# A change to a kernel

A Trainium2 kernel in raw Bass. Each change is traced through the code before it is run; then its result is given, and at the end why.

## The inputs

From the reference program:

~~~python
D_MODEL = 1024
BATCH = 1
SEQ = 1024
DEPTH = 1
DEC_BATCH = 8
DEC_SEQ = 16
PAST_LEN = 128
CHUNK = 64
MIX_WIDTH = D_MODEL
RMS_EPS = 1e-6
R_HEAD_DIM = 64
R_WIDTH = MIX_WIDTH // 2
R_HEADS = R_WIDTH // R_HEAD_DIM
R_DECAY_LORA = 64
R_AAA_LORA = 64
R_GATE_LORA = 160
P_RWKV = 3 * R_WIDTH + R_DECAY_LORA + R_AAA_LORA + R_GATE_LORA
R_SPLITS = (R_WIDTH, 2 * R_WIDTH, 3 * R_WIDTH, 3 * R_WIDTH + R_DECAY_LORA,
            3 * R_WIDTH + R_DECAY_LORA + R_AAA_LORA)
LN_X_EPS = 64e-5
L2_EPS = 1e-12
A_HEAD_DIM = 64
A_WIDTH = MIX_WIDTH - R_WIDTH
A_HEADS = A_WIDTH // A_HEAD_DIM
A_KV_HEADS = 2
A_GROUP = A_HEADS // A_KV_HEADS
A_KV_WIDTH = A_KV_HEADS * A_HEAD_DIM
A_SCALE = A_HEAD_DIM ** -0.5
WINDOW = 128
W_CHUNKS = WINDOW // CHUNK
BAND = (W_CHUNKS + 1) * CHUNK
P_TOTAL = P_RWKV + A_WIDTH + 2 * A_KV_WIDTH
PEER_HEADS = 8
PEER_QDIM = 256
PEER_HALF = PEER_QDIM // 2
N_KEYS = 128
N_EXPERTS = N_KEYS * N_KEYS
PEER_TOPK = 16
PEER_BLOCK = 256
~~~

The reference program's inputs, by name, type and shape:

~~~text
x_prompt: float32 [1, 1024, 1024]
x_sample: float32 [8, 16, 1024]
state_rwkv_shift: float32 [1, 8, 1, 1824]
state_rwkv_wkv: float32 [1, 8, 8, 64, 64]
cache_swa_k: float32 [1, 8, 128, 2, 64]
cache_swa_v: float32 [1, 8, 128, 2, 64]
norm_mix_g: float32 [1, 1024]
w_in: float32 [1, 1024, 2592]
rwkv_mu: float32 [1, 1824]
rwkv_w0: float32 [1, 512]
rwkv_w2: float32 [1, 64, 512]
rwkv_a0: float32 [1, 512]
rwkv_a2: float32 [1, 64, 512]
rwkv_g2: float32 [1, 160, 512]
rwkv_k_k: float32 [1, 512]
rwkv_k_a: float32 [1, 512]
rwkv_r_k: float32 [1, 8, 64]
rwkv_ln_w: float32 [1, 512]
rwkv_ln_b: float32 [1, 512]
attn_sinks: float32 [1, 8]
attn_out_g: float32 [1, 512]
w_out: float32 [1, 1024, 1024]
norm_ffn_g: float32 [1, 1024]
peer_w_q: float32 [1, 1024, 2048]
peer_key1: float32 [1, 128, 128]
peer_key2: float32 [1, 128, 128]
peer_down: float32 [1, 16384, 1024]
peer_up: float32 [1, 16384, 1024]
norm_final_g: float32 [1024]
~~~

## The kernel

This version passes the check below. Parts that the changes do not touch are left out, as marked.

~~~python
import math
from contextlib import ExitStack
import numpy as np
import concourse.bass as bass
from concourse import mybir
F32 = mybir.dt.float32
U32 = mybir.dt.uint32
ALU = mybir.AluOpType
ACT = mybir.ActivationFunctionType
AX = mybir.AxisListType
P = 128
D = 1024
SEQ = 1024
SAMPLES, STEPS = 8, 16
TOKENS = SEQ + SAMPLES * STEPS
TILES = TOKENS // P
PROMPT_TILES = SEQ // P
HEADS, HD = 8, 64
RW = HEADS * HD
LORA = 64
GLORA = 160
# ... lines 22 to 25 left out
PAIRS = HEADS // 2
# ... lines 27 to 33 left out
TOPK = 16
SLOTS = 8 * TOPK
TRI_I, TRI_X, TRI_S, IND, MASK2, MASKN, RC_COLS = 0, 128, 256, 384, 392, 648, 776
RKC, LNW, LNB, OUTG, SINK = 0, RW, 2 * RW, 3 * RW, 4 * RW
# ... lines 38 to 45 stand in the diff
    def __init__(self, ctx, nc, name, per=1, first=None):
        self.sem, self.per, self.first = ctx.enter_context(nc.semaphore(name)), per, first or per
    def due(self, t, k):
        return k if isinstance(t, int) and t == 0 else t * self.per + (self.first - self.per + k)
    def of(self, t):
# ... lines 51 to 64 left out
def row(vec):
    return vec.rearrange("(a n) -> a n", a=1)
def project(nc, A, C):
    with ExitStack() as ctx:
        def sb(name, shape, dt=F32):
            return ctx.enter_context(nc.sbuf_tensor("pj_" + name, shape, dt))
        def signal(name, per=1):
# ... lines 72 to 74 left out
        ident = sb("ident_a", [P, P])
# ... lines 76 to 103 left out
            sp.dma_start(ident[:, :], A["ident"]).then_inc(const_loaded.sem, 16)
# ... lines 105 to 192 left out
        def _(pe):
# ... lines 194 to 229 left out
            products(TILES - 2, 1, TILES // 2 - 1)
# ... lines 231 to 253 stand in the diff
    for last, slots, on_vector in STAGES:
        for m in range(first, last + 1):
            upto.append(round(done + slots * (m - first + 1) / (last - first + 1)))
            share[m] = on_vector
        first, done = last + 1, done + slots
# ... lines 259 to 266 left out
SLOTS_UPTO, ON_VECTOR = stage_tables()
HALF = SLOTS // 2
ON_PE = [s for s in range(SLOTS) if s not in ON_VECTOR]
class Experts:
    def __init__(self, *work, first, last):
        self.work, self.first, self.last, self.mark, self.done = work, first, last, BEGIN - 1, [0] * len(work)
    def upto(self, mark, table=SLOTS_UPTO):
        while self.mark < mark:
            self.mark += 1
            if self.mark == BEGIN:
                self.first()
            for n, (run, lag) in enumerate(self.work):
                end = table[max(0, min(self.mark - lag, len(table) - 1))]
                if end > self.done[n]:
                    run(range(self.done[n], end))
                    self.done[n] = end
# ... lines 283 to 292 left out
        self.ahead, self.experts, self.mark = ahead, experts, 0
    def upto(self, mark):
        while self.mark < mark:
            self.mark += 1
            if self.ahead and self.mark < BEGIN:
                self.ahead.upto(MARKS + self.mark)
            if self.ahead and self.mark == BEGIN:
                self.ahead.finish()
            self.experts.upto(self.mark)
class Alone:
    def upto(self, mark):
        pass
def constants(nc, ctx):
    sb = lambda name, shape: ctx.enter_context(nc.sbuf_tensor("cn_" + name, shape, F32))
    return {
        "ident": sb("ident", [P, P]),
        "ident2": sb("ident2", [P, HD]),
        "rc": sb("rc", [P, RC_COLS]),
        "bc": sb("bc", [P, BC_COLS]),
        "w2a2": sb("w2a2", [P, 2 * RW]),
# ... lines 313 to 321 stand in the diff
             (C["w2a2"][0:LORA, 0:RW], A["w2"]), (C["w2a2"][LORA:P, RW:], A["a2"]),
             (C["g2a"][:, :], A["g2"][0:P, :]), (C["g2b"][0:GLORA - P, :], A["g2"][P:GLORA, :]),
# ... lines 324 to 357 stand in the diff
        bk = sb("bk", [P, 2, RW])
        arT = sb("arT", [P, PAIRS, 2 * P])
        bkT = sb("bkT", [P, 2, PAIRS, P])
# ... lines 361 to 367 stand in the diff
        expert = sb("expert", [P, SLOTS], U32)
        stat = sb("stat", [P, 4])
        def part(buf, at, shape):
            names = "abcd"[:len(buf.shape) - 1]
            flat = buf[tuple([slice(None)] * len(buf.shape))]
            if len(buf.shape) > 2:
                flat = flat.rearrange(f"p {' '.join(names)} -> p ({' '.join(names)})")
            n = math.prod(shape)
            flat = flat[:, at:at + n]
            if len(shape) == 2:
                flat = flat.rearrange("p (a b) -> p a b", b=shape[1])
            if len(shape) == 3:
                flat = flat.rearrange("p (a b c) -> p a b c", b=shape[1], c=shape[2])
            return flat
# ... lines 382 to 384 left out
        X = part(p_cur, 0, (HEADS, P))
        rpT = part(p_cur, HEADS * P, (PAIRS, P))
# ... lines 387 to 393 stand in the diff
        aT = part(arT, 0, (KC, P))
        wring = [part(buf, at, (D,)) for buf, at in ((ex, 0), (ex, D), (fac, 0), (fac, D), (p_cur, 0), (xs, 0))]
# ... lines 396 to 403 left out
        ps = ctx.enter_context(nc.psum_tensor("mx_ps", [P, 8, 512], F32))
        bank = lambda n: ps[:, n, :]
# ... lines 406 to 408 left out
        GB = (0, 1, 4, 5)
# ... lines 410 to 413 left out
        tile_end = flag("mix_tile_end", 3, 4)
# ... lines 415 to 421 left out
        xs_ready = flag("xs_ready")
# ... lines 423 to 432 stand in the diff
        kk_norm = flag("kk_norm")
        factors = flag("factors", 5)
# ... lines 435 to 452 left out
        gh_out = flag("gh_out", 4, SAMPLES)
        g_ready = flag("g_ready", 4, SAMPLES)
# ... lines 455 to 461 stand in the diff
        gn_std = flag("gn_std")
        y_done = flag("y_done")
# ... lines 464 to 494 left out
        sexp = flag("sexp")
# ... lines 496 to 502 stand in the diff
        coefs = flag("coefs", SLOTS)
        diags = flag("diags", len(ON_PE))
        pe_used = flag("pe_used", len(ON_PE))
        dve_used = flag("dve_used", len(ON_VECTOR))
        ssq2_ready = flag("ssq2_ready")
# ... lines 508 to 513 stand in the diff
            sample = m["sample"]
# ... lines 515 to 518 left out
            for dst, name in ((mu, "mu"), (kac, "k_a")):
                sp.dma_start(dst, row(A[name]).to_broadcast([P, A[name].shape[0]])).then_inc(vec_in.sem, 16)
            if sample:
                sp.wait_ge(prev_in.sem, prev_in.due(t, 16))
                sp.dma_start(xs[0:P:STEPS, :], A["state_shift"]).then_inc(prev_fix.sem, 16)
                for b in range(SAMPLES):
                    sp.dma_start(m["kv"][:, b, 0:P], A["cache_k"][b]).then_inc(kv_in2.sem, 16)
# ... lines 526 to 535 stand in the diff
                             .rearrange("(n p) c -> p n c", p=P)).then_inc(kv_in.sem, 16)
                sp.dma_start(m["amask"][:, :], A["mask_prompt"][bass.ds(src, P), :]).then_inc(mask_in.sem, 16)
        def mix_scalar(act, t, m, slots):
            sample, nk, width = m["sample"], m["nk"], m["width"]
            blocks = lambda ap, n: ap.rearrange("p (a n) -> p a n", n=n)
            if not sample:
                act.wait_ge(tile_end.sem, tile_end.due(t, 0))
# ... lines 543 to 554 left out
            act.wait_ge(kk_ss.sem, kk_ss.due(t, 1))
# ... lines 556 to 563 stand in the diff
            act.activation(ex[:, 2, :], bank(5), ACT.Exp, scale=-1.0).then_inc(exps_ready.sem, 1)
            act.activation(ex[:, 0, :], bank(5), ACT.Exp).then_inc(exps_ready.sem, 1)
            act.activation(ex[:, 3, :], bank(0), ACT.Exp).then_inc(exps_ready.sem, 1)
            act.activation(pc[:, :, :], blocks(ps[:, 1, 0:32], 8), ACT.Exp).then_inc(exps_ready.sem, 1)
            slots.upto(7)
            for n, dst in enumerate((arT[:, :, 0:P], arT[:, :, P:2 * P], bT, kT)):
                act.wait_ge(facT_out.sem, facT_out.due(t, n + 1))
                act.activation(dst, blocks(bank(2 + n), P), ACT.Copy).then_inc(facT_ready.sem, 1)
# ... lines 572 to 577 left out
            for i in range(m["applied"] - 1):
# ... lines 579 to 582 left out
                ins = act.activation(pwT[:, i % 2, :, :], blocks(banks(2, 2), P), ACT.Copy)
                if i < m["applied"] - 2:
                    ins = act.activation(pw[:, (i + 1) % 2, :, :], blocks(banks(4, 2), P), ACT.Copy)
                ins.then_inc(sq_ready.sem, 1)
            slots.upto(17)
            act.wait_ge(y0_out.sem, y0_out.due(t, 1))
            act.activation(y[:, :], bank(3), ACT.Copy).then_inc(y0_ready.sem, 1)
            for n in range(m["maps"]):
                slots.upto(18 + n)
                if n >= 4:
# ... lines 593 to 602 stand in the diff
            slots.upto(28)
            act.wait_ge(qkT_out.sem, qkT_out.due(t, 1))
            act.activation(qT[:, :, :], blocks(bank(1), P), ACT.Copy)
            act.activation(m["keyT"], banks(m["kt_bank"], 3)[:, 0:nk * P], ACT.Copy).then_inc(qkT_ready.sem, 1)
# ... lines 607 to 621 left out
        def mix_vector(dve, t, m, slots):
            link = Link(dve, dve_link, t)
            sample, nk, width = m["sample"], m["nk"], m["width"]
            B = lambda c, n: bc[:, c:c + n]
            h3 = lambda ap: ap.rearrange("p (h c) -> p h c", c=HD)
            blocks = lambda ap, n: ap.rearrange("p (a n) -> p a n", n=n)
            per_head = lambda ap: ap.unsqueeze(2).to_broadcast([P, HEADS, HD])
            r, k, vv = (xs[:, n * RW:(n + 1) * RW] for n in range(3))
# ... lines 630 to 636 left out
            link(dve.tensor_tensor(xs[:, :], xs[:, :], mu, ALU.mult))
# ... lines 638 to 668 stand in the diff
                if sample:
                    link(dve.tensor_tensor(bk[:, n, :], f[:, :], ex[:, 3, :], ALU.mult))
                    dve.tensor_scalar(m["bk_odd"][:, n, :], bk[:, n, :], m["rowm"][:, 1:2], None, ALU.mult)
                    ins = dve.tensor_scalar(bk[:, n, :], bk[:, n, :], m["rowm"][:, 0:1], None, ALU.mult)
                else:
                    ins = dve.tensor_tensor(bk[:, n, :], f[:, :], ex[:, 3, :], ALU.mult)
            ins.then_inc(factors.sem, 1)
# ... lines 676 to 691 left out
            for i in range(m["applied"]):
# ... lines 693 to 696 left out
                dve.tensor_tensor(X, X, blocks(banks(0, 2), P), ALU.add).then_inc(x_ready.sem, 1)
            slots.upto(17)
            dve.wait_ge(rp_out.sem, rp_out.due(t, 1))
            ins = dve.tensor_tensor(rpT, blocks(bank(2), P), arT[:, :, P:2 * P], ALU.add)
            if sample:
                link(ins)
                cm = lambda e: m["colm"][:, e, :].unsqueeze(1).to_broadcast([P, PAIRS, P])
# ... lines 704 to 725 stand in the diff
            for n in range(m["maps"]):
                slots.upto(22 + n)
                next_state(n)
# ... lines 729 to 752 stand in the diff
                slots.upto(29 + h)
# ... lines 754 to 756 left out
                link(dve.tensor_tensor(m["sc"][d], bank(m["sc_bank"][d])[:, 0:width],
                                       m["amask"][:, :], ALU.add))
                link(dve.tensor_reduce(ast[:, 0, h:h + 1], m["sc"][d], AX.X, ALU.max))
# ... lines 760 to 764 left out
            dve.tensor_tensor(ast[:, 4, :], B(SINK, HEADS), ast[:, 1, :], ALU.subtract).then_inc(sink_in.sem, 1)
            dve.wait_ge(sink_exp.sem, sink_exp.due(t, 1))
            link(dve.tensor_tensor(ast[:, 5, :], ast[:, 3, :], ast[:, 4, :], ALU.add))
# ... lines 768 to 775 stand in the diff
            dve.wait_ge(o_std.sem, o_std.due(t, 1))
            link(dve.reciprocal(ast[:, 7, :], ast[:, 6, :]))
            link(dve.tensor_tensor(h3(y[:, :]), h3(y[:, :]), per_head(ast[:, 7, :]), ALU.mult))
            dve.tensor_tensor(cat[:, RW:D], y[:, :], B(OUTG, RW), ALU.mult).then_inc(cat_ready.sem, 1)
            link.close()
        def mix_tensor(pe, t, m, slots):
            sample, nk, width = m["sample"], m["nk"], m["width"]
            half = lambda o: slice(o * HD, (o + 1) * HD)
            if not sample:
                pe.wait_ge(tile_end.sem, tile_end.due(t, 0))
            pe.matmul(bank(4), ones(KK_ROW), g2b[KK_ROW:KK_ROW + 1, :], start=True, stop=True,
                      tile_position=(KK_ROW, 0)).then_inc(kkc_out.sem, 1)
# ... lines 788 to 791 left out
            pe.transpose(ps[0:GLORA - P, 0, 2 * P:3 * P], lora[:, 2 * P:], ident[:, :]).then_inc(loraT_out.sem, 1)
            slots.upto(3)
            pe.wait_ge(loraT_ready.sem, loraT_ready.due(t, 1))
            for n, at in enumerate((W0_ROW, A0_ROW)):
                pe.matmul(bank(1 + n), loraT[:, 0:P], w2a2[:, n * RW:(n + 1) * RW], start=True, stop=False)
# ... lines 797 to 806 stand in the diff
            pe.matmul(bank(0), rc[:, TRI_S:TRI_S + P], sa[:, 0, :], start=True, stop=True)
            for q in range(PAIRS):
                last = pe.matmul(ps[:, 1, 8 * q:8 * q + 8], sa[:, 0, q * P:(q + 1) * P], rc[:, IND:IND + 8],
# ... lines 810 to 816 stand in the diff
                for q in range(PAIRS):
# ... lines 818 to 881 left out
            def transition(n):
                b = n % 4
                factor = m["bk_odd"] if n >= 4 else bk
                rows = slice(32 * b, 32 * b + 32)
                for h in range(HEADS):
# ... lines 887 to 895 left out
                    last = pe.matmul(ps[half(o), GB[b], 256 + q * HD:256 + (q + 1) * HD], kappa, value,
                                     start=False, stop=True, tile_position=tp)
# ... lines 898 to 913 stand in the diff
                rows = slice(32 * b, 32 * b + 32)
                pe.wait_ge(g_ready.sem, g_ready.due(t, n + 1))
                pe.wait_ge(h_ready.sem, h_ready.due(t, n + 1))
                if sample:
                    if n == 0:
                        pe.wait_ge(s_loaded.sem, 32 * SAMPLES)
                    if n >= 2:
                        pe.wait_ge(s_ready.sem, s_ready.due(t, n - 1))
# ... lines 922 to 930 stand in the diff
            slots.upto(28)
            pe.wait_ge(kv_in.sem, kv_in.due(t, 16))
# ... lines 933 to 938 stand in the diff
                last = pe.transpose(ps[:, m["kt_bank"] + n // 4, (n % 4) * P:(n % 4 + 1) * P],
                                    m["kv"][:, n, 0:P], ident[:, :])
            last.then_inc(qkT_out.sem, 1)
            def scores(h):
# ... lines 943 to 946 left out
                if sample:
                    for j in range(4):
                        pe.matmul(ps[32 * j:32 * j + 32, out, 0:2 * P], qT[half(g), h % 4, 32 * j:32 * j + 32],
                                  m["keyT"][half(g), 2 * j * P:(2 * j + 2) * P], start=True, stop=True,
                                  tile_position=(g * HD, 32 * j))
# ... lines 952 to 1157 left out
        with ExitStack() as own:
            def sb1(name, shape):
# ... lines 1160 to 1166 stand in the diff
                "column": lambda n: 2 * (n % 4) + n // 4,
                "kv": sb1("kv", [P, NK, 256]), "amask": sb1("amask", [P, 3 * P]), "keyT": keyT_s[:, :],
# ... lines 1169 to 1175 stand in the diff
            def _(sp):
                sp.dma_start(m["rowm"][:, :], A["rowm"]).then_inc(consts.sem, 16)
# ... lines 1178 to 1187 left out
                for dst, src in copies:
                    sp.dma_start(dst, src).then_inc(copied.sem, 16)
# ... lines 1190 to 1196 stand in the diff
                sp.wait_ge(copied.sem, 16 * len(copies))
            @block.scalar
            def _(act):
                mix_scalar(act, 0, m, none)
                route_scalar(act, 0, none)
            @block.vector
# ... lines 1203 to 1209 stand in the diff
            @block.tensor
# ... lines 1211 to 1214 left out
        with ExitStack() as own:
            def sb2(name, shape, dt=F32):
                return own.enter_context(nc.sbuf_tensor("ex_" + name, shape, dt))
            two = lambda buf, at: [part(buf, at + n * 2 * P, (2 * P,)) for n in range(2)]
# ... lines 1219 to 1237 stand in the diff
            def experts_gpsimd(pool, t):
                pool.wait_ge(handed.sem, handed.due(t, 1)).then_inc(row_free.sem, 1)
# ... lines 1240 to 1253 stand in the diff
                        act.wait_ge(dotted.sem, dotted.due(t, s + 1))
# ... lines 1255 to 1259 left out
                    for s in slots:
                        if s in ON_PE:
                            n = ON_PE.index(s)
                            act.wait_ge(coefs.sem, coefs.due(t, s + 1))
                            act.wait_ge(pe_used.sem, pe_used.due(t, n + 1))
                            act.activation(diag[:, n % DIAGS, :], ident[:, :], ACT.Copy, scale=coef[:, s:s + 1])\
                               .then_inc(diags.sem, 1)
                def last():
                    act.wait_ge(ssq2_ready.sem, ssq2_ready.due(t, 1))
                    act.activation(stat[:, 3:4], stat[:, 3:4], ACT.Sqrt).then_inc(std2_ready.sem, 1)
                return Experts((coefficients, 0), first=lambda: None, last=last)
            def experts_tensor(pe, t):
# ... lines 1272 to 1279 stand in the diff
                                                 start=n == 0, stop=n == len(ON_PE) - 1)
                            last.then_inc(pe_used.sem, 1)
                return Experts((add, ADD_LAG), first=lambda: None, last=lambda: None)
            def hand_over(dve, t):
# ... lines 1284 to 1291 stand in the diff
                    dve.tensor_copy(x2c[:, :], x2[:, :]).then_inc(end_link.sem, 1)
# ... lines 1293 to 1307 stand in the diff
                                                     in1=x2c[:, :], op0=ALU.mult, op1=ALU.add)\
                               .then_inc(dve_used.sem, 1)
                def last():
                    link = Link(dve, end_link, t)
                    link.n = 1
                    dve.wait_ge(dve_used.sem, dve_used.due(t, len(ON_VECTOR) + VECTOR_CREDIT))
                    dve.wait_ge(pe_used.sem, pe_used.due(t, len(ON_PE) + DIAGS))
# ... lines 1315 to 1318 left out
                       .then_inc(ssq2_ready.sem, 1)
# ... lines 1320 to 1326 stand in the diff
                return Experts((dots, 0), (add, ADD_LAG), first=first, last=last)
            block = own.enter_context(nc.Block())
            T = PROMPT_TILES
            @block.sync
            def _(sp):
                sp.sem_inc(y_stored.sem, 16)
                sp.dma_start(rc[:, :], A["rc"][0]).then_inc(late_consts.sem, 16)
                sp.wait_ge(late_consts.sem, 16)
                sp.sem_inc(tile_end.sem, 1)
# ... lines 1336 to 1347 stand in the diff
            @block.gpsimd
# ... lines 1349 to 1352 left out
            def _(act):
                act.sem_inc(tile_end.sem, 1)
                ahead = None
                for t in range(T):
                    experts = experts_scalar(act, t)
# ... lines 1358 to 1403 left out
        C = constants(nc, ctx)
# ... lines 1405 to 1409 left out
    rc = np.zeros((2, P, RC_COLS), np.float32)
    decay = np.float32(-math.exp(-0.5))
    for v, c in enumerate((32, STEPS)):
        same = tok // c == col // c
# ... lines 1414 to 1468 left out
    A = {name: nc.dram_tensor(name, x.shape, F32, kind="ExternalInput").ap() for name, x in arrays.items()}
# ... lines 1470 to 1479 left out
~~~

## The check

Each version is built for the chip and then run in the instruction-level simulator with its race detector on. The run must end, and the outputs must be finite and agree with the reference within bounds. A version can fail by a data race, a semaphore race, a deadlock, NaN or inf, wrong values, a read of memory that it has not written, or a refusal by the build. The simulator fills memory that was never written with NaN and refuses most reads of bytes that still belong to an earlier tile.

## Change 1, to the kernel above

~~~diff
--- before.py
+++ after.py
@@ -38,8 +38,8 @@
 BC_COLS = 4 * RW + HEADS
 NEG = -1e30
 W0_ROW, A0_ROW, KK_ROW = 32, 64, 96
-DVE_LINKS = 55
-DVE_LINKS_SAMPLE = 58
+DVE_LINKS = 56
+DVE_LINKS_SAMPLE = 63
 ROUTE_LINKS = 43
 END_LINKS = 5
 class Signal:
@@ -231,23 +231,23 @@
             products(TILES - 1, 0, TILES // 2)
 CAND = [(0, 1, 16), (1, 1, 8), (2, 1, 5), (3, 1, 4), (4, 1, 3), (5, 3, 2), (8, 8, 1)]
 NCAND = sum(n * m for _, n, m in CAND)
-RING = 8
+RING = 11
 DIAGS = 8
 VECTOR_CREDIT = 8
 WRING = 6
 MARKS = 71
 BEGIN, END = 6, MARKS + 4
-STAGES = ((7, 3, 0.3),
-          (16, 21, 0.5),
-          (25, 18, 0.4),
-          (28, 7, 0.1),
-          (38, 22, 0.3),
-          (42, 7, 0.7),
-          (48, 11, 0.8),
-          (59, 16, 0.0),
-          (67, 12, 0.0),
-          (71, 2, 0.3),
-          (END, 9, 0.3))
+STAGES = ((6, 2, 0.5), (7, 4, 0.5),
+          (16, 19, 0.4),
+          (25, 16, 0.4),
+          (28, 7, 0.2),
+          (38, 21, 0.3),
+          (42, 5, 0.7),
+          (48, 9, 0.8),
+          (59, 17, 0.0),
+          (67, 13, 0.0),
+          (71, 4, 0.3),
+          (MARKS + 1, 1, 0.5), (MARKS + 2, 0, 0.5), (MARKS + 3, 5, 0.5), (END, 5, 0.5))
 ADD_LAG = 1
 def stage_tables():
     upto, share, first, done = [0] * BEGIN, {}, BEGIN, 0
@@ -313,9 +313,8 @@
         "g2a": sb("g2a", [P, RW]),
         "g2b": sb("g2b", [P, RW]),
         "keysT": sb("keysT", [P, 2, P]),
-        "gain_final": sb("gain_final", [P, D]),
         "iota": sb("iota", [P, NCAND]),
-        "G": sb("G", [P, 4, PAIRS, P]), "H": sb("H", [P, 4, PAIRS, P]),
+        "G": sb("G", [P, 4, PAIRS, HD]), "H": sb("H", [P, 4, PAIRS, HD]),
     }
 def constant_loads(A, C):
     loads = [(C["ident"][:, :], A["ident"]), (C["ident2"][:, :], A["ident2"]), (C["rc"][:, :], A["rc"][1]),
@@ -324,34 +323,27 @@
              (C["g2b"][W0_ROW:W0_ROW + 1, :], row(A["w0"])), (C["g2b"][A0_ROW:A0_ROW + 1, :], row(A["a0"])),
              (C["g2b"][KK_ROW:KK_ROW + 1, :], row(A["k_k"])),
              (C["keysT"][:, 0, :], A["key1T"]), (C["keysT"][:, 1, :], A["key2T"]),
-             (C["gain_final"][:, :], row(A["norm_final"]).to_broadcast([P, D])),
              (C["iota"][:, :], row(A["iota"]).to_broadcast([P, NCAND]))]
     for name, at, n in (("r_k", RKC, RW), ("ln_w", LNW, RW), ("ln_b", LNB, RW), ("out_g", OUTG, RW),
                         ("sinks", SINK, HEADS)):
         loads.append((C["bc"][:, at:at + n], row(A[name]).to_broadcast([P, n])))
     return loads
 def constant_zeros(C):
-    return (C["w2a2"][0:LORA, RW:], C["w2a2"][LORA:P, 0:RW], C["G"][:, :, :, :], C["H"][:, :, :, :])
+    return (C["w2a2"][0:LORA, RW:], C["w2a2"][LORA:P, 0:RW])
 def mix_and_route(nc, A, C):
     with ExitStack() as ctx:
         def sb(name, shape, dt=F32):
             return ctx.enter_context(nc.sbuf_tensor("mx_" + name, shape, dt))
         def flag(name, per=1, first=None):
             return Signal(ctx, nc, name, per, first)
-        ident, ident2, rc, bc, w2a2, g2a, g2b, keysT, gain_f, iota, G, H = (C[n] for n in (
-            "ident", "ident2", "rc", "bc", "w2a2", "g2a", "g2b", "keysT", "gain_final", "iota", "G", "H"))
+        ident, ident2, rc, bc, w2a2, g2a, g2b, keysT, iota, G, H = (C[n] for n in (
+            "ident", "ident2", "rc", "bc", "w2a2", "g2a", "g2b", "keysT", "iota", "G", "H"))
         p_cur = sb("p_cur", [P, P_TOTAL])
         xs = sb("xs", [P, P_RWKV])
-        lora = sb("lora", [P, 2 * LORA + GLORA])
         loraT = sb("loraT", [P, 3 * P])
         sa = sb("sa", [P, 2, RW])
-        gate_r = sb("gate_r", [P, RW])
         ex = sb("ex", [P, 4, RW])
         pc = sb("pc", [P, PAIRS, 8])
-        kk = sb("kk", [P, RW])
-        k2 = sb("k2", [P, RW])
-        work = sb("work", [P, RW])
-        work2 = sb("work2", [P, RW])
         small = sb("small", [P, 8, HEADS])
         bonus = sb("bonus", [P, HEADS])
         fac = sb("fac", [P, 4, RW])
@@ -361,7 +353,7 @@
         pqb = sb("pqb", [P, 2, PAIRS, 2 * P])
         pqk = sb("pqk", [P, 2, PAIRS, 2 * P])
         y = sb("y", [P, RW])
-        S = sb("S", [P, PAIRS, P])
+        S = sb("S", [P, PAIRS, HD])
         ast = sb("ast", [P, 8, HEADS])
         best = sb("best", [P, 8, TOPK])
         gate = sb("gate", [P, 8, TOPK])
@@ -387,7 +379,9 @@
         mu = part(ex, 0, (P_RWKV,))
         kac = part(arT, 0, (RW,))
         cat = part(sa, 0, (D,))
-        qT = part(kk, 0, (PAIRS, P))
+        kk, k2, work2, work = (part(pqb, n * RW, (RW,)) for n in range(4))
+        qT = part(pqb, 2 * RW, (PAIRS, P))
+        lora = part(fac, 0, (2 * LORA + GLORA,))
         big = part(pqb, 0, (16, P))
         gain = part(pqb, 0, (D,))
         s12 = part(pqk, 0, (16, P))
@@ -423,10 +417,10 @@
         lora_in = flag("lora_in")
         loraT_out = flag("loraT_out")
         loraT_ready = flag("loraT_ready")
-        lora_out = flag("lora_out", 2)
+        lora_out = flag("lora_out")
         kkc_out = flag("kkc_out")
         sig_ready = flag("sig_ready")
-        gate_ready = flag("gate_ready")
+        gate_out = flag("gate_out")
         cum_done = flag("cum_done")
         exps_ready = flag("exps_ready", 5)
         kk_ss = flag("kk_ss")
@@ -455,7 +449,6 @@
         h_ready = flag("h_ready", 4, SAMPLES)
         st_out = flag("st_out", 4, SAMPLES)
         s_ready = flag("s_ready", 4, SAMPLES)
-        s_zeroed = flag("s_zeroed")
         s_loaded = flag("s_loaded")
         s_stored = flag("s_stored")
         gn_var = flag("gn_var")
@@ -496,7 +489,7 @@
         route_link = flag("route_dve_link", ROUTE_LINKS)
         passed = flag("dve_passed")
         handed = flag("handed", 2)
-        row_in = [flag(f"row_in{r}", 16 * len(range(r, SLOTS, RING))) for r in range(RING)]
+        row_in = [flag(f"row_in{r}", 16) for r in range(RING)]
         row_free = flag("row_free")
         dotted = flag("dotted", SLOTS)
         gelued = flag("gelued", SLOTS)
@@ -508,6 +501,7 @@
         std2_ready = flag("std2_ready")
         y_ready = flag("y_ready")
         y_stored = flag("y_stored", 16)
+        gain_f_in = flag("gain_f_in", 16)
         end_link = flag("end_dve_link", END_LINKS)
         proj = A["proj"]
         def mix_sync(sp, t, m, src):
@@ -526,10 +520,9 @@
                     sp.dma_start(m["kv"][:, b, P:2 * P], A["cache_v"][b]).then_inc(kv_in2.sem, 16)
                 sp.dma_start(m["kv"][:, SAMPLES, :], proj[bass.ds(P + src, P), K0:P_TOTAL]).then_inc(kv_in.sem, 16)
                 sp.dma_start(m["amask"][:, :], A["mask_sample"]).then_inc(mask_in.sem, 16)
-                sp.wait_ge(s_zeroed.sem, 1)
                 for b in range(SAMPLES):
                     for o in range(2):
-                        sp.dma_start(m["S"](b)[o * HD:(o + 1) * HD, :, o * HD:(o + 1) * HD],
+                        sp.dma_start(m["S"](b)[o * HD:(o + 1) * HD, :, :],
                                      A["state_wkvT"][b, o]).then_inc(s_loaded.sem, 16)
             else:
                 sp.dma_start(m["kv"][:, :, :], proj[bass.ds(src, 2 * P), K0:P_TOTAL]
@@ -556,8 +549,6 @@
             act.activation(small[:, 1, :], small[:, 0, :], ACT.Sqrt).then_inc(kk_norm.sem, 1)
             act.wait_ge(lora_out.sem, lora_out.due(t, 1))
             act.activation(sa[:, :, :], ps[:, 1:3, :], ACT.Sigmoid).then_inc(sig_ready.sem, 1)
-            act.wait_ge(lora_out.sem, lora_out.due(t, 2))
-            act.activation(gate_r[:, :], bank(3), ACT.Copy).then_inc(gate_ready.sem, 1)
             slots.upto(5)
             act.wait_ge(cum_done.sem, cum_done.due(t, 1))
             act.activation(ex[:, 1, :], bank(4), ACT.Exp).then_inc(exps_ready.sem, 1)
@@ -593,10 +584,8 @@
                     act.wait_ge(st_out.sem, st_out.due(t, n - 3))
                     act.wait_ge(s_ready.sem, s_ready.due(t, n - 3))
                 act.wait_ge(g_ready.sem, g_ready.due(t, n + 1))
-                for o in range(2):
-                    q = slice(o * HD, (o + 1) * HD)
-                    ins = act.activation(H[q, n % 4, :, q], blocks(ps[q, GB[n % 4], 256:512], HD), ACT.Copy)
-                ins.then_inc(h_ready.sem, 1)
+                act.activation(H[:, n % 4, :, :], blocks(ps[:, GB[n % 4], 256:512], HD), ACT.Copy)\
+                   .then_inc(h_ready.sem, 1)
             slots.upto(26)
             act.wait_ge(gn_var.sem, gn_var.due(t, 1))
             act.activation(small[:, 5, :], small[:, 4, :], ACT.Sqrt).then_inc(gn_std.sem, 1)
@@ -638,31 +627,31 @@
             dve.tensor_tensor(xs[:, :], xs[:, :], p_cur[:, 0:P_RWKV], ALU.add).then_inc(xs_ready.sem, 1)
             dve.wait_ge(xs_ready.sem, xs_ready.due(t, 1))
             dve.wait_ge(kkc_out.sem, kkc_out.due(t, 1))
-            link(dve.tensor_tensor(kk[:, :], k, bank(4), ALU.mult))
-            link(dve.tensor_tensor(work[:, :], kk[:, :], kk[:, :], ALU.mult))
-            dve.tensor_reduce(small[:, 0, :], h3(work[:, :]), AX.X, ALU.add).then_inc(kk_ss.sem, 1)
+            link(dve.tensor_tensor(kk, k, bank(4), ALU.mult))
+            link(dve.tensor_tensor(work, kk, kk, ALU.mult))
+            dve.tensor_reduce(small[:, 0, :], h3(work), AX.X, ALU.add).then_inc(kk_ss.sem, 1)
             slots.upto(3)
             dve.wait_ge(kk_norm.sem, kk_norm.due(t, 1))
             link(dve.tensor_scalar(small[:, 1, :], small[:, 1, :], L2_EPS, None, ALU.max))
             link(dve.reciprocal(small[:, 1, :], small[:, 1, :]))
-            link(dve.tensor_tensor(h3(kk[:, :]), h3(kk[:, :]), per_head(small[:, 1, :]), ALU.mult))
+            link(dve.tensor_tensor(h3(kk), h3(kk), per_head(small[:, 1, :]), ALU.mult))
             slots.upto(4)
             dve.wait_ge(sig_ready.sem, sig_ready.due(t, 1))
             a = sa[:, 1, :]
-            link(dve.scalar_tensor_tensor(out=work[:, :], in0=a, scalar=-1.0, in1=kac, op0=ALU.add, op1=ALU.mult))
-            link(dve.scalar_tensor_tensor(out=k2[:, :], in0=work[:, :], scalar=1.0, in1=k, op0=ALU.add, op1=ALU.mult))
-            link(dve.tensor_tensor(work2[:, :], kk[:, :], a, ALU.mult))
-            link(dve.tensor_tensor(work[:, :], r, k2[:, :], ALU.mult))
-            link(dve.tensor_tensor(work[:, :], work[:, :], B(RKC, RW), ALU.mult))
-            dve.tensor_reduce(bonus[:, :], h3(work[:, :]), AX.X, ALU.add)
+            link(dve.scalar_tensor_tensor(out=work, in0=a, scalar=-1.0, in1=kac, op0=ALU.add, op1=ALU.mult))
+            link(dve.scalar_tensor_tensor(out=k2, in0=work, scalar=1.0, in1=k, op0=ALU.add, op1=ALU.mult))
+            link(dve.tensor_tensor(work2, kk, a, ALU.mult))
+            link(dve.tensor_tensor(work, r, k2, ALU.mult))
+            link(dve.tensor_tensor(work, work, B(RKC, RW), ALU.mult))
+            dve.tensor_reduce(bonus[:, :], h3(work), AX.X, ALU.add)
             slots.upto(5)
             dve.wait_ge(exps_ready.sem, exps_ready.due(t, 1))
-            dve.scalar_tensor_tensor(out=fac[:, 0, :], in0=kk[:, :], scalar=-1.0, in1=ex[:, 1, :],
+            dve.scalar_tensor_tensor(out=fac[:, 0, :], in0=kk, scalar=-1.0, in1=ex[:, 1, :],
                                      op0=ALU.mult, op1=ALU.mult).then_inc(factors.sem, 1)
             dve.wait_ge(exps_ready.sem, exps_ready.due(t, 3))
             dve.tensor_tensor(fac[:, 1, :], r, ex[:, 0, :], ALU.mult).then_inc(factors.sem, 1)
-            dve.tensor_tensor(fac[:, 2, :], work2[:, :], ex[:, 2, :], ALU.mult).then_inc(factors.sem, 1)
-            dve.tensor_tensor(fac[:, 3, :], k2[:, :], ex[:, 2, :], ALU.mult).then_inc(factors.sem, 1)
+            dve.tensor_tensor(fac[:, 2, :], work2, ex[:, 2, :], ALU.mult).then_inc(factors.sem, 1)
+            dve.tensor_tensor(fac[:, 3, :], k2, ex[:, 2, :], ALU.mult).then_inc(factors.sem, 1)
             slots.upto(6)
             dve.wait_ge(exps_ready.sem, exps_ready.due(t, 4))
             for n, f in enumerate((work2, k2)):
@@ -704,22 +693,28 @@
                 dve.tensor_tensor(m["rpT_odd"][:, :, :], rpT, cm(1), ALU.mult)
                 ins = dve.tensor_tensor(rpT, rpT, cm(0), ALU.mult)
             ins.then_inc(rp_ready.sem, 1)
+            def decays(n):
+                dve.wait_ge(exps_ready.sem, exps_ready.due(t, 5))
+                first = m["column"](n)
+                step = m["column"](n + 1) - first
+                of = pc[:, :, first:first + 3 * step + 1:step].rearrange("p q n -> p n q").unsqueeze(3)
+                link(dve.tensor_tensor(G[:, :, :, :], of.to_broadcast([P, 4, PAIRS, HD]),
+                                       ident2[:, :].unsqueeze(1).unsqueeze(1).to_broadcast([P, 4, PAIRS, HD]), ALU.mult))
             def state_map(n):
+                if n >= 4:
+                    b = m["column"](n)
+                    link(dve.tensor_tensor(G[:, n % 4, :, :], pc[:, :, b:b + 1].to_broadcast([P, PAIRS, HD]),
+                                           ident2[:, :].unsqueeze(1).to_broadcast([P, PAIRS, HD]), ALU.mult))
                 dve.wait_ge(gh_out.sem, gh_out.due(t, n + 1))
-                b = m["column"](n)
-                for o in range(2):
-                    s = slice(o * HD, (o + 1) * HD)
-                    for q in range(PAIRS):
-                        ins = dve.scalar_tensor_tensor(out=G[s, n % 4, q, s], in0=ident2[s, :],
-                                                       scalar=pc[s, q, b:b + 1],
-                                                       in1=ps[s, GB[n % 4], q * HD:(q + 1) * HD],
-                                                       op0=ALU.mult, op1=ALU.add)
-                ins.then_inc(g_ready.sem, 1)
+                dve.tensor_tensor(G[:, n % 4, :, :], G[:, n % 4, :, :], blocks(ps[:, GB[n % 4], 0:256], HD), ALU.add)\
+                   .then_inc(g_ready.sem, 1)
             def next_state(n):
                 dve.wait_ge(st_out.sem, st_out.due(t, n + 1))
                 dve.wait_ge(h_ready.sem, h_ready.due(t, n + 1))
-                dve.tensor_tensor(m["S"](m["column"](n)), blocks(bank(2 + n % 2), P), H[:, n % 4, :, :], ALU.add)\
+                dve.tensor_tensor(m["S"](m["column"](n)), blocks(ps[:, m["st_banks"][n % 2], 0:256], HD), H[:, n % 4, :, :],
+                                  ALU.add)\
                    .then_inc(s_ready.sem, 1)
+            decays(0)
             for n in range(4):
                 slots.upto(18 + n)
                 state_map(n)
@@ -729,24 +724,27 @@
                 if n + 4 < m["maps"]:
                     state_map(n + 4)
             dve.wait_ge(y0_ready.sem, y0_ready.due(t, 1))
-            link(dve.tensor_tensor(y[:, :], y[:, :], bank(m["y_bank"]), ALU.add))
+            y0, y1 = m["y_banks"]
+            of_heads = lambda ap: ap.rearrange("p (q o c) -> p o q c", o=2, c=HD)
+            link(dve.tensor_tensor(of_heads(y[:, :]), of_heads(y[:, :]),
+                                   ps[:, y0:y1 + 1:y1 - y0, 0:256].rearrange("p o (q c) -> p o q c", c=HD), ALU.add))
             link(dve.tensor_reduce(small[:, 2, :], h3(y[:, :]), AX.X, ALU.add))
             link(dve.tensor_scalar(small[:, 2, :], small[:, 2, :], 1.0 / HD, None, ALU.mult))
             link(dve.tensor_tensor(h3(y[:, :]), h3(y[:, :]), per_head(small[:, 2, :]), ALU.subtract))
-            link(dve.tensor_tensor(work[:, :], y[:, :], y[:, :], ALU.mult))
-            link(dve.tensor_reduce(small[:, 3, :], h3(work[:, :]), AX.X, ALU.add))
+            link(dve.tensor_tensor(work, y[:, :], y[:, :], ALU.mult))
+            link(dve.tensor_reduce(small[:, 3, :], h3(work), AX.X, ALU.add))
             dve.tensor_scalar(small[:, 4, :], small[:, 3, :], 1.0 / HD, LN_EPS, ALU.mult, ALU.add)\
                .then_inc(gn_var.sem, 1)
-            link(dve.tensor_tensor(h3(work[:, :]), per_head(bonus[:, :]), h3(vv), ALU.mult))
+            link(dve.tensor_tensor(h3(work), per_head(bonus[:, :]), h3(vv), ALU.mult))
             slots.upto(27)
             dve.wait_ge(gn_std.sem, gn_std.due(t, 1))
             link(dve.reciprocal(small[:, 5, :], small[:, 5, :]))
             link(dve.tensor_tensor(h3(y[:, :]), h3(y[:, :]), per_head(small[:, 5, :]), ALU.mult))
             link(dve.tensor_tensor(y[:, :], y[:, :], B(LNW, RW), ALU.mult))
             link(dve.tensor_tensor(y[:, :], y[:, :], B(LNB, RW), ALU.add))
-            link(dve.tensor_tensor(y[:, :], y[:, :], work[:, :], ALU.add))
-            dve.wait_ge(gate_ready.sem, gate_ready.due(t, 1))
-            dve.tensor_tensor(cat[:, 0:RW], y[:, :], gate_r[:, :], ALU.mult).then_inc(y_done.sem, 1)
+            link(dve.tensor_tensor(y[:, :], y[:, :], work, ALU.add))
+            dve.wait_ge(gate_out.sem, gate_out.due(t, 1))
+            dve.tensor_tensor(cat[:, 0:RW], y[:, :], bank(2), ALU.mult).then_inc(y_done.sem, 1)
             dve.wait_ge(mask_in.sem, mask_in.due(t, 16))
             for h in range(HEADS):
                 d = h % 2
@@ -768,8 +766,8 @@
             link(dve.reciprocal(ast[:, 5, :], ast[:, 5, :]))
             dve.wait_ge(o_out.sem, o_out.due(t, 8))
             link(dve.tensor_tensor(h3(y[:, :]), h3(bank(m["o_bank"])), per_head(ast[:, 5, :]), ALU.mult))
-            link(dve.tensor_tensor(work[:, :], y[:, :], y[:, :], ALU.mult))
-            link(dve.tensor_reduce(ast[:, 6, :], h3(work[:, :]), AX.X, ALU.add))
+            link(dve.tensor_tensor(work, y[:, :], y[:, :], ALU.mult))
+            link(dve.tensor_reduce(ast[:, 6, :], h3(work), AX.X, ALU.add))
             dve.tensor_scalar(ast[:, 6, :], ast[:, 6, :], 1.0 / HD, RMS_EPS, ALU.mult, ALU.add)\
                .then_inc(o_var.sem, 1)
             slots.upto(38)
@@ -797,10 +795,6 @@
                 last = pe.matmul(bank(1 + n), ones(at), g2b[at:at + 1, :], start=False, stop=True,
                                  tile_position=(at, 0))
             last.then_inc(lora_out.sem, 1)
-            pe.matmul(bank(3), loraT[:, P:2 * P], g2a[:, :], start=True, stop=False)
-            pe.matmul(bank(3), loraT[0:GLORA - P, 2 * P:3 * P], g2b[0:GLORA - P, :], start=False, stop=True)\
-              .then_inc(lora_out.sem, 1)
-            slots.upto(5)
             pe.wait_ge(sig_ready.sem, sig_ready.due(t, 1))
             pe.matmul(bank(4), rc[:, TRI_X:TRI_X + P], sa[:, 0, :], start=True, stop=True)
             pe.matmul(bank(5), rc[:, TRI_I:TRI_I + P], sa[:, 0, :], start=True, stop=True)
@@ -810,7 +804,6 @@
                                  start=True, stop=True)
             last.then_inc(cum_done.sem, 1)
             slots.upto(7)
-            pe.wait_ge(gate_ready.sem, gate_ready.due(t, 1))
             pe.wait_ge(exps_ready.sem, exps_ready.due(t, 5))
             pe.wait_ge(factors.sem, factors.due(t, 5))
             for n in range(4):
@@ -898,16 +891,16 @@
                 last.then_inc(gh_out.sem, 1)
             def state_product(n):
                 for q in range(PAIRS):
-                    last = pe.matmul(ps[:, 2 + n % 2, q * P:(q + 1) * P], G[:, n % 4, q, :],
-                                     m["S"](m["column"](n))[:, q, :],
-                                     start=True, stop=True)
+                    for o in range(2):
+                        last = pe.matmul(ps[half(o), m["st_banks"][n % 2], q * HD:(q + 1) * HD], G[half(o), n % 4, q, :],
+                                         m["S"](m["column"](n))[half(o), q, :],
+                                         start=True, stop=True, tile_position=(o * HD, o * HD))
                 last.then_inc(st_out.sem, 1)
             for n in range(4):
                 slots.upto(18 + n)
                 transition(n)
             pe.wait_ge(rp_ready.sem, rp_ready.due(t, 1))
             pe.wait_ge(y0_ready.sem, y0_ready.due(t, 1))
-            y_bank = m["y_bank"]
             for n in range(m["maps"]):
                 slots.upto(22 + n)
                 b, odd = n % 4, n >= 4
@@ -922,9 +915,10 @@
                 elif n:
                     pe.wait_ge(s_ready.sem, s_ready.due(t, n))
                 for q in range(PAIRS):
-                    pe.matmul(ps[rows, y_bank, q * P:(q + 1) * P], (m["rpT_odd"] if odd else rpT)[:, q, rows],
-                              m["S"](m["column"](n))[:, q, :], start=not sample or (q == 0 and not odd), stop=not sample or odd,
-                              skip_group_check=sample)
+                    for o in range(2):
+                        pe.matmul(ps[rows, m["y_banks"][o], q * HD:(q + 1) * HD], (m["rpT_odd"] if odd else rpT)[half(o), q, rows],
+                                  m["S"](m["column"](n))[half(o), q, :], start=not sample or (q == 0 and not odd),
+                                  stop=not sample or odd, skip_group_check=sample, tile_position=(o * HD, 32 * b))
                 state_product(n)
                 if n + 4 < m["maps"]:
                     transition(n + 4)
@@ -933,6 +927,9 @@
             if sample:
                 pe.wait_ge(kv_in2.sem, 16 * 2 * SAMPLES)
             pe.wait_ge(s_ready.sem, s_ready.due(t, m["maps"]))
+            pe.matmul(bank(2), loraT[:, P:2 * P], g2a[:, :], start=True, stop=False)
+            pe.matmul(bank(2), loraT[0:GLORA - P, 2 * P:3 * P], g2b[0:GLORA - P, :], start=False, stop=True)\
+              .then_inc(gate_out.sem, 1)
             for j in range(4):
                 pe.transpose(ps[:, 1, j * P:(j + 1) * P], p_cur[:, Q0 + j * P:Q0 + (j + 1) * P], ident[:, :])
             for n in range(nk):
@@ -1160,7 +1157,7 @@
                 return own.enter_context(nc.sbuf_tensor("st_" + name, shape, F32))
             NK = SAMPLES + 1
             keyT_s = sb1("keyT", [P, NK * P])
-            states = sb1("states", [P, SAMPLES, PAIRS, P])
+            states = sb1("states", [P, SAMPLES, PAIRS, HD])
             sc_s, prT_s = (sb1(n, [P, 2, 3 * P]) for n in ("scores", "probsT"))
             m = {
                 "sample": True, "nk": NK, "width": 3 * P, "maps": SAMPLES, "applied": 4,
@@ -1169,7 +1166,7 @@
                 "sc": [sc_s[:, n, :] for n in range(2)], "prT": [prT_s[:, n, :] for n in range(2)],
                 "bk_odd": sb1("bk_odd", [P, 2, RW]), "rpT_odd": sb1("rpT_odd", [P, PAIRS, P]),
                 "rowm": sb1("rowm", [P, 2]), "colm": sb1("colm", [P, 2, P]), "S": lambda b: states[:, b, :, :],
-                "kt_bank": 3, "sc_bank": [5, 2], "prT_bank": [3, 4], "o_bank": 1, "y_bank": 6,
+                "kt_bank": 3, "sc_bank": [5, 2], "prT_bank": [3, 4], "o_bank": 1, "y_banks": (6, 7), "st_banks": (2, 3),
             }
             block = own.enter_context(nc.Block())
             @block.sync
@@ -1190,7 +1187,7 @@
                 sp.wait_ge(s_ready.sem, SAMPLES)
                 for b in range(SAMPLES):
                     for o in range(2):
-                        sp.dma_start(A["wkvT_sample"][b, o], m["S"](b)[o * HD:(o + 1) * HD, :, o * HD:(o + 1) * HD])\
+                        sp.dma_start(A["wkvT_sample"][b, o], m["S"](b)[o * HD:(o + 1) * HD, :, :])\
                           .then_inc(s_stored.sem, 16)
                 route_sync(sp, 0, SEQ)
                 sp.wait_ge(s_stored.sem, 32 * SAMPLES)
@@ -1203,7 +1200,6 @@
             def _(dve):
                 dve.memset(loraT[32:64, 2 * P:], 1.0)
                 dve.memset(loraT[64:P, 2 * P:], 1.0).then_inc(ones_ready.sem, 1)
-                dve.memset(states[:, :, :, :], 0.0).then_inc(s_zeroed.sem, 1)
                 dve.wait_ge(consts.sem, 32)
                 mix_vector(dve, 0, m, none)
                 route_vector(dve, 0, none)
@@ -1219,19 +1215,22 @@
             m = {
                 "sample": False, "nk": 2, "width": 2 * P, "maps": 4, "applied": 5,
                 "column": lambda n: n, "S": lambda b: S[:, :, :],
-                "kv": sb2("kv", [P, 2, 256]), "amask": sb2("amask", [P, 2 * P]), "keyT": part(work2, 0, (2 * P,)),
-                "sc": two(k2, 0), "prT": two(sb2("probsT", [P, 4 * P]), 0),
-                "kt_bank": 4, "sc_bank": [5, 2], "prT_bank": [3, 4], "o_bank": 1, "y_bank": 0,
+                "kv": sb2("kv", [P, 2, 256]), "amask": sb2("amask", [P, 2 * P]), "keyT": part(pqk, 8 * P, (2 * P,)),
+                "sc": two(pqk, 4 * P), "prT": two(pqk, 0),
+                "kt_bank": 4, "sc_bank": [5, 2], "prT_bank": [3, 4], "o_bank": 1, "y_banks": (0, 3), "st_banks": (2, 2),
             }
             x2c = sb2("x2c", [P, D])
             tnc = sb2("tnc", [P, D])
-            y_out = part(pqk, 0, (D,))
+            y_out, gain_f = part(pqk, 0, (D,)), part(pqk, D, (D,))
             expert_c = sb2("expert_c", [P, SLOTS], U32)
             gate_c = sb2("gate_c", [P, SLOTS])
             coef = sb2("coef", [P, SLOTS])
             diag = sb2("diag", [P, DIAGS, P])
             rows = sb2("rows", [P, RING, 2 * D])
             down, up = rows[:, :, 0:D], rows[:, :, D:2 * D]
+            def load_gain(sp, t):
+                sp.wait_ge(tile_end.sem, tile_end.due(t, 0))
+                sp.dma_start(gain_f, row(A["norm_final"]).to_broadcast([P, D])).then_inc(gain_f_in.sem, 16)
             def store_y(sp, t):
                 sp.wait_ge(y_ready.sem, y_ready.due(t, 1))
                 sp.dma_start(A["y"][bass.ds(t * P, P), :], y_out).then_inc(y_stored.sem, 16)
@@ -1240,14 +1239,14 @@
                 for s in range(SLOTS):
                     if s == HALF:
                         pool.wait_ge(handed.sem, handed.due(t, 2)).then_inc(row_free.sem, 1)
-                    old = s - RING if s >= RING else max(range(s, SLOTS, RING))
-                    used, on, credit = (dve_used, ON_VECTOR, VECTOR_CREDIT) if old in ON_VECTOR else (pe_used, ON_PE, DIAGS)
-                    count = on.index(old) + 1 + credit - (len(on) if s < RING else 0)
-                    assert count > 0
-                    pool.wait_ge(used.sem, used.due(t, count)).then_inc(row_free.sem, 1)
-                    pool.indirect_dma_start(rows[:, s % RING, :], None, A["experts"],
+                    g = t * SLOTS + s
+                    if g >= RING:
+                        u, old = divmod(g - RING, SLOTS)
+                        used, on, credit = (dve_used, ON_VECTOR, VECTOR_CREDIT) if old in ON_VECTOR else (pe_used, ON_PE, DIAGS)
+                        pool.wait_ge(used.sem, used.due(u, on.index(old) + 1 + credit)).then_inc(row_free.sem, 1)
+                    pool.indirect_dma_start(rows[:, g % RING, :], None, A["experts"],
                                             bass.IndirectOffsetOnAxis(expert_c[:, s:s + 1], 0))\
-                        .then_inc(row_in[s % RING].sem, 16)
+                        .then_inc(row_in[g % RING].sem, 16)
             def experts_scalar(act, t):
                 def coefficients(slots):
                     for s in slots:
@@ -1272,8 +1271,9 @@
                 def add(slots):
                     for s in slots:
                         if s in ON_PE:
-                            n, r = ON_PE.index(s), s % RING
-                            pe.wait_ge(row_in[r].sem, row_in[r].due(t, 16 * (s // RING + 1)))
+                            n, g = ON_PE.index(s), t * SLOTS + s
+                            r = g % RING
+                            pe.wait_ge(row_in[r].sem, 16 * (g // RING + 1))
                             pe.wait_ge(diags.sem, diags.due(t, n + 1))
                             for c in range(2):
                                 last = pe.matmul(bank(6 + c), diag[:, n % DIAGS, :], up[:, r, c * 512:(c + 1) * 512],
@@ -1284,8 +1284,8 @@
                 dve.tensor_copy(expert_c[:, 0:HALF], expert[:, 0:HALF]).then_inc(handed.sem, 1)
             def experts_vector(dve, t):
                 def first():
-                    for n in row_in:
-                        dve.wait_ge(n.sem, n.due(t, 0))
+                    for r in range(RING if t else 0):
+                        dve.wait_ge(row_in[r].sem, 16 * len(range(r, t * SLOTS, RING)))
                     dve.tensor_copy(expert_c[:, HALF:], expert[:, HALF:]).then_inc(handed.sem, 1)
                     dve.tensor_copy(tnc[:, :], tn[:, :])
                     dve.tensor_copy(gate_c[:, :], gate[:, :, :].rearrange("p h k -> p (h k)"))
@@ -1293,15 +1293,16 @@
                     dve.wait_ge(end_link.sem, end_link.due(t, 1))
                 def dots(slots):
                     for s in slots:
-                        r = s % RING
-                        dve.wait_ge(row_in[r].sem, row_in[r].due(t, 16 * (s // RING + 1)))
+                        g = t * SLOTS + s
+                        r = g % RING
+                        dve.wait_ge(row_in[r].sem, 16 * (g // RING + 1))
                         dve.tensor_tensor_reduce(out=down[:, r, :], in0=down[:, r, :], in1=tnc[:, :],
                                                  scale=1.0, scalar=0.0, op0=ALU.mult, op1=ALU.add,
                                                  accum_out=coef[:, s:s + 1]).then_inc(dotted.sem, 1)
                 def add(slots):
                     for s in slots:
                         if s in ON_VECTOR:
-                            n, r = ON_VECTOR.index(s), s % RING
+                            n, r = ON_VECTOR.index(s), (t * SLOTS + s) % RING
                             dve.wait_ge(coefs.sem, coefs.due(t, s + 1))
                             dve.wait_ge(dve_used.sem, dve_used.due(t, n + VECTOR_CREDIT))
                             dve.scalar_tensor_tensor(out=x2c[:, :], in0=up[:, r, :], scalar=coef[:, s:s + 1],
@@ -1320,7 +1321,8 @@
                     dve.wait_ge(std2_ready.sem, std2_ready.due(t, 1))
                     link(dve.reciprocal(stat[:, 3:4], stat[:, 3:4]))
                     dve.wait_ge(y_stored.sem, y_stored.due(t, 16))
-                    link(dve.scalar_tensor_tensor(out=y_out, in0=x2c[:, :], scalar=stat[:, 3:4], in1=gain_f[:, :],
+                    dve.wait_ge(gain_f_in.sem, 16 * (min(t, T - 1) + 1))
+                    link(dve.scalar_tensor_tensor(out=y_out, in0=x2c[:, :], scalar=stat[:, 3:4], in1=gain_f,
                                                   op0=ALU.mult, op1=ALU.mult))
                     dve.sem_inc(y_ready.sem, 1)
                     link.close()
@@ -1336,12 +1338,14 @@
                 for t in range(T):
                     mix_sync(sp, t + 1, m, t * P)
                     if t:
+                        load_gain(sp, t + 1)
                         store_y(sp, t - 1)
                     route_sync(sp, t + 1, t * P)
+                load_gain(sp, T + 1)
                 store_y(sp, T - 1)
                 store_y(sp, T)
                 for o in range(2):
-                    sp.dma_start(A["wkvT_prompt"][o], S[o * HD:(o + 1) * HD, :, o * HD:(o + 1) * HD])\
+                    sp.dma_start(A["wkvT_prompt"][o], S[o * HD:(o + 1) * HD, :, :])\
                       .then_inc(s_stored.sem, 16)
                 sp.wait_ge(y_stored.sem, 16 * (T + 2))
                 sp.wait_ge(s_stored.sem, 32 * (SAMPLES + 1))
~~~

### Trace

1. Inventory, in diff order.
   - Constants: DVE link totals 55→56 and 58→63, `RING` 8→11, `STAGES` redrawn.
   - Constants memory: `gain_final` goes; `G`, `H`, `S`, `states` shrink to `HD` columns; zero fills for `G`, `H` go.
   - Aliases: `kk, k2, work2, work` and `qT` into `pqb`; `lora` into `fac`; prompt `keyT`, `sc`, `prT` and `gain_f` into `pqk`.
   - Signals: `lora_out` becomes one, `gate_ready` becomes `gate_out`, `s_zeroed` goes, `gain_f_in` comes, `row_in` is counted by a global slot `g`.
   - ACT: the gate copy goes; `H` is one copy.
   - DVE: `decays`, new `state_map`, `next_state`, y sum, gate read from bank 2.
   - PE: gate products move late to bank 2; state and y products are split by half.
   - Loads, stores, pool, add and dots use the new shapes and `g`.

2. Link totals. `decays(0)` adds one link on every tile: 55+1=56. In the sample, `state_map(4..7)` each add one: 58+1+4=63. Other changed link lines keep their number. The constants agree.

3. Space per partition. Freed in the common and prompt scopes: `gain_final` 4 KiB, `lora` 1.1, `gate_r` 2, four work buffers 8, `G` and `H` 8, `S` 1, `probsT` 2, about 26 KiB. Added: three rows of 8 KiB, 24 KiB. The total does not grow.

4. `pqb` has 2048 columns: kk 0..511, k2 512..1023, work2 1024..1535, work 1536..2047. Does a masked product overwrite `k2` before `bk` uses it? The products need `factors` at 5, and that increment follows both `bk` forms. Later `work` is written after DVE has waited `st_out` for the last map, behind every transition on PE, and MATMULs complete in program order. `qT` takes 1024..1535, disjoint from the late `work`, and ACT writes it after `qkT_out`. Closed.

5. `lora` occupies `fac` 0..287. DVE writes `fac[:, 0, :]` after `exps_ready` 1, which follows `cum_done`, then PE's `lora_out`, behind the lora transposes. `loraT` remains available for the late gate product; its visible rewrite needs the next tile's transposes.

6. Decay operand. Prompt columns are 0,1,2,3: slice 0:4:1. Sample columns for n=0..3 are 0,2,4,6: slice 0:7:2. Reordered to n,q it matches `G[P,4,PAIRS,HD]`. For n=4 column 1 is used, and `next_state(0)` has waited `st_out` 1, so the read of `G[:,0]` is over. `decays` waits `exps_ready` 5, so `pc` exists. RAW between multiply and add passes through a link.

7. Are zero fills still needed? `G` and `H` are written over all four pairs' blocks before use. `states[:, b]` is filled by two DMAs of 64 partitions, and PE waits 32*8=256 on `s_loaded`. No off-diagonal block is read now.

8. State products. Half o reads partitions 64o.. and writes the same PSUM partitions with `tile_position=(64o,64o)`: two row tiles, different quadrants. Prompt uses bank 2 for all n; PE waits `s_ready` n before product n, so `next_state(n-1)` has read it. Sample n=2 waits `s_ready` 1, so bank 2 is free; n=7 waits 6, so bank 3 from n=5 is free.

9. y products. Row tile 0 writes bank 0 (prompt) or 6 (sample), row tile 64 writes 3 or 7. The Trainium skill's PSUM page says different row tiles may not access one bank together; separate banks answer it. Prompt n=0 enters bank 0 after `g_ready` and `h_ready` 1, and bank 3 after `y0_ready`. In the sample, each quadrant clears at q=0 of its even map, q=1..3 overwrite clear bits, and n=4..7 accumulate. DVE reads banks 0:4:3 or 6:8:1 after the last `st_out`, behind the y matmuls. Layout h=2q+o agrees with `(q o c)`.

10. Gate. With bank 3's early use gone, the removed `gate_ready` wait guards nothing else: facT banks 2..5 are covered by `sig_ready`, `exps_ready` 5. The late product enters bank 2 after all `s_ready`. Is bank 2 then overwritten by scores? `sc_bank` is `[5, 2]`, so `scores(1)` writes it, while DVE reads the gate just before `y_done`. The waits at the head of `scores(h)` and its callers are left out. The printed lines establish neither an ordering nor its absence; this stays the main uncertainty.

11. PE lost `slots.upto(5)` before `sig_ready`. Stages sum to 117 by mark 71, then 118, 118, 123, 128. PE at mark 74 has added slots 0..117. DVE at mark 75 needs row 127, released by slot 116, already added. DVE's adds there stop at 123, whose coefficients ACT can produce at mark 74. No cycle appears.

12. Ring. g=0..10 need no release. g=11 waits slot 0 of tile 0. g=128: r=7, count 16*12=192, release divmod(117,128)=(0,117). g=1151: r=7, count 1680, release tile 8 slot 116. Each issue follows consumption of the previous row in its slot, so counts cannot mix. `first` for t=1 waits len(range(r,128,11)) loads per row, 12 for r=0..7 and 11 for the rest, before rewriting the second half of `expert_c`. The first half is copied after DVE's dots have passed slot 64.

13. New mark 6 starts two dots, and at mark 7 PE adds slot 0 and DVE adds slot 1. Banks 6 and 7 of the old tile are read in `last`, before these dots in DVE order; `coefs` and `diags` follow `dotted`. Closed.

14. `gain_f` is `pqk` 1024..2047. `load_gain` for index 2 waits `tile_end` 7, after the route's `s12` work. DVE consumes it in the old tile's `last`, at mark 6, before the new tile's products. Eight loads occur; experts 0..7 wait 16..128, expert 8 waits 128 again with the gain untouched. The final wait is 3*9+1=28, matching four initial credits and eight prompt tiles. `y_out` at 0..1023 does not overlap it.

15. Prompt attention: `prT` 0..511, `sc` 512..1023, `keyT` 1024..1279, disjoint, written after the recurrence products.

16. Forecast. Counts, shapes, shared columns and ring values hold. The riskiest new access is the gate read of bank 2 beside `scores(1)`, whose guard is in unprinted lines; if absent it would be a bank race. Among visible new accesses the riskiest is the `gain_f` load into `pqk`, closed by `sp.wait_ge(tile_end.sem, tile_end.due(t, 0))` and the `gain_f_in` wait. A pass is expected with real doubt.

Verdict before the run: it passes the check (chance of passing: 64 in 100).

### Result

The version passed the check. It also gave the right result on a Trainium2 chip.

## Why change 1 passed

A near version failed with a data race:

~~~text
PsumBankConflict: PSUM bank conflict (core 0): PE WRITE(mx_ps) and the earlier PE WRITE(mx_ps) both use PSUM bank 6, partitions 0-31, and nothing orders them: the earlier instruction is PE instruction #760 and engine PE is only synchronized with PE instructions through #687. PSUM collision: two Tensor Engine matmuls from different row tiles (stationary operands at SBUF partitions 0 and 64, tiling mode 64x32) write the same PSUM bank quadrant (partitions 0-31 and 0-31) without ordering. The PE array runs different row tiles of one tiling mode concurrently; on trn2 this is NRT error 1004 (PSUM_COLLISION) at 4 or more fp32 columns per matmul and silently wrong sums at 1-2 columns.
[cut]
~~~

From that version to this one (the hunks that bear on the fault; 2 others are left out):

~~~diff
--- before.py
+++ after.py
@@ -725,5 +725,8 @@
                     state_map(n + 4)
             dve.wait_ge(y0_ready.sem, y0_ready.due(t, 1))
-            link(dve.tensor_tensor(y[:, :], y[:, :], bank(m["y_bank"]), ALU.add))
+            y0, y1 = m["y_banks"]
+            of_heads = lambda ap: ap.rearrange("p (q o c) -> p o q c", o=2, c=HD)
+            link(dve.tensor_tensor(of_heads(y[:, :]), of_heads(y[:, :]),
+                                   ps[:, y0:y1 + 1:y1 - y0, 0:256].rearrange("p o (q c) -> p o q c", c=HD), ALU.add))
             link(dve.tensor_reduce(small[:, 2, :], h3(y[:, :]), AX.X, ALU.add))
             link(dve.tensor_scalar(small[:, 2, :], small[:, 2, :], 1.0 / HD, None, ALU.mult))
@@ -899,5 +902,4 @@
             pe.wait_ge(rp_ready.sem, rp_ready.due(t, 1))
             pe.wait_ge(y0_ready.sem, y0_ready.due(t, 1))
-            y_bank = m["y_bank"]
             for n in range(m["maps"]):
                 slots.upto(22 + n)
@@ -915,7 +917,6 @@
                 for q in range(PAIRS):
                     for o in range(2):
-                        h = 2 * q + o
-                        pe.matmul(ps[rows, y_bank, h * HD:(h + 1) * HD], (m["rpT_odd"] if odd else rpT)[half(o), q, rows],
-                                  m["S"](m["column"](n))[half(o), q, :], start=not sample or (h == 0 and not odd),
+                        pe.matmul(ps[rows, m["y_banks"][o], q * HD:(q + 1) * HD], (m["rpT_odd"] if odd else rpT)[half(o), q, rows],
+                                  m["S"](m["column"](n))[half(o), q, :], start=not sample or (q == 0 and not odd),
                                   stop=not sample or odd, skip_group_check=sample, tile_position=(o * HD, 32 * b))
                 state_product(n)
@@ -1166,5 +1167,5 @@
                 "bk_odd": sb1("bk_odd", [P, 2, RW]), "rpT_odd": sb1("rpT_odd", [P, PAIRS, P]),
                 "rowm": sb1("rowm", [P, 2]), "colm": sb1("colm", [P, 2, P]), "S": lambda b: states[:, b, :, :],
-                "kt_bank": 3, "sc_bank": [5, 2], "prT_bank": [3, 4], "o_bank": 1, "y_bank": 6,
+                "kt_bank": 3, "sc_bank": [5, 2], "prT_bank": [3, 4], "o_bank": 1, "y_banks": (6, 7), "st_banks": (2, 3),
             }
             block = own.enter_context(nc.Block())
@@ -1217,5 +1218,5 @@
                 "kv": sb2("kv", [P, 2, 256]), "amask": sb2("amask", [P, 2 * P]), "keyT": part(pqk, 8 * P, (2 * P,)),
                 "sc": two(pqk, 4 * P), "prT": two(pqk, 0),
-                "kt_bank": 4, "sc_bank": [5, 2], "prT_bank": [3, 4], "o_bank": 1, "y_bank": 0,
+                "kt_bank": 4, "sc_bank": [5, 2], "prT_bank": [3, 4], "o_bank": 1, "y_banks": (0, 3), "st_banks": (2, 2),
             }
             x2c = sb2("x2c", [P, D])
~~~

The easiest place to break was the y product. It splits each head pair into K=64 matmuls with `tile_position=(o * HD, 32 * b)`, so for one map the row tiles at partitions 0 and 64 produce output on the same 32 PSUM partitions. The message and the Trainium skill's PSUM page state the same rule: different row tiles of one tiling mode must not write one bank quadrant unordered, and PE queue order does not prevent it.

The near version sent both halves to `ps[rows, y_bank, ...]`, with `"y_bank": 6` in the sample. The message names bank 6, partitions 0-31, stationary operands at partitions 0 and 64, and mode 64x32. That is likely the `o` = 0 and `o` = 1 pair of a map with `b` = 0.

This version writes `m["y_banks"][o]`: (6, 7) in the sample and (0, 3) for prompts, so each row tile has its own bank. The DVE sum gathers both banks with `y0:y1 + 1:y1 - y0`. Since prompt y now takes bank 3, prompt state products use `"st_banks": (2, 2)`. Waiting on `s_ready` at n before product n keeps bank 2 free for reuse.

State products also use two row tiles in one bank, but half `o` writes `half(o)`, which lies in different quadrants.

The trace in hindsight. The forecast was right. Step 9 decided it: it named the row-tile rule and the separate banks. Step 8 covered the state products and the reuse of bank 2.

Step 12 is false in "12 for r=0..7 and 11 for the rest". `range(7, 128, 11)` has 11 members, so it is 12 for r=0..6 and 11 for r=7..10, giving 84+44=128. The code computes this itself, so the finding stands. Step 13 calls mark 6 new, but the old first stage `(7, 3, 0.3)` began at mark 6 as well and gave it `round(1.5)` = 2 slots. The count there is unchanged, and only the share value of the mark moved, from 0.3 to 0.5.

Step 10 left open whether `scores(1)` is ordered after the gate read of bank 2. The lines are left out; the simulator pass shows no race there in the checked run. Steps 5, 13 and 14 also lean on unprinted code for the `loraT` rewrite, the read of banks 6 and 7, and the `s12` work.

To carry over. When a full-height matmul is split into row tiles, list the bank and 32-partition quadrant each row tile writes, and check that no two row tiles of one tiling mode share one unordered; then recheck every other user of any bank newly taken.
